# Tile 0 cross-attention scores computed ahead of time into the h_psum banks

A Trainium2 kernel in raw Bass, reviewed for correctness before it was run.

## The reference

~~~python
import math
import jax, jax.numpy as jnp
from jax import lax
import numpy as np
D_MODEL = 1024
BATCH = 1
SEQ = 256
DEPTH = 1
HEAD_DIM = 64
N_HEADS_MOBA = 8
N_HEADS_FOX = 8
MOBA_WIDTH = N_HEADS_MOBA * HEAD_DIM
FOX_WIDTH = N_HEADS_FOX * HEAD_DIM
MIX_WIDTH = MOBA_WIDTH + FOX_WIDTH
IN_WIDTH = 3 * MOBA_WIDTH + 3 * FOX_WIDTH + N_HEADS_FOX
MOBA_BLOCK = 256
MOBA_TOPK = 3
MOBA_QCHUNK = 64
FOX_QBLOCK = 128
N_BUCKETS = 32
MAX_DISTANCE = 128
N_MEM = 256
XATTN_HEADS = 4
XATTN_HEAD_DIM = D_MODEL // XATTN_HEADS
PEER_HEADS = 8
PEER_NKEYS = 128
PEER_N_EXPERTS = PEER_NKEYS * PEER_NKEYS
PEER_TOPK = 16
PEER_DKEY = 128
PEER_TOKEN_CHUNK = 128
EPS = 1e-6
NEG_INF = -1e30
kernel_name = "hymba_moba_fox_peer_layer"
def rmsnorm(x, g):
    xf = x.astype(jnp.float32)
    y = xf * lax.rsqrt(jnp.mean(xf * xf, axis=-1, keepdims=True) + EPS)
    return (y * g.astype(jnp.float32)).astype(x.dtype)
def t5_bucket(dist):
    max_exact = N_BUCKETS // 2
    d = jnp.maximum(dist, 0)
    df = jnp.maximum(d, 1).astype(jnp.float32)
    large = max_exact + (jnp.log(df / max_exact) / math.log(MAX_DISTANCE / max_exact)
                         * (N_BUCKETS - max_exact)).astype(jnp.int32)
    large = jnp.minimum(large, N_BUCKETS - 1)
    return jnp.where(d < max_exact, d, large)
def moba_attention(q, k, v, rel_bias):
    B, S, H, Dh = q.shape
    scale = Dh ** -0.5
    pad = (-S) % MOBA_BLOCK
    kp = jnp.pad(k, ((0, 0), (0, pad), (0, 0), (0, 0)))
    vp = jnp.pad(v, ((0, 0), (0, pad), (0, 0), (0, 0)))
    nblk = (S + pad) // MOBA_BLOCK
    kk = min(MOBA_TOPK, nblk)
    kh = kp.reshape(B, nblk, MOBA_BLOCK, H, Dh).transpose(0, 3, 1, 2, 4)
    vh = vp.reshape(B, nblk, MOBA_BLOCK, H, Dh).transpose(0, 3, 1, 2, 4)
    kmean = jnp.mean(kh.astype(jnp.float32), axis=3).astype(q.dtype)
    nq = S // MOBA_QCHUNK
    qc = q.reshape(B * nq, MOBA_QCHUNK, H, Dh)
    b_idx = jnp.repeat(jnp.arange(B, dtype=jnp.int32), nq)
    c_idx = jnp.tile(jnp.arange(nq, dtype=jnp.int32), B)
    head_ix = jnp.arange(H)
    offs = jnp.arange(MOBA_BLOCK, dtype=jnp.int32)
    blk = jnp.arange(nblk, dtype=jnp.int32)
    def one_chunk(args):
        qb, b, c = args
        kb, vb, km = kh[b], vh[b], kmean[b]
        t = c * MOBA_QCHUNK + jnp.arange(MOBA_QCHUNK, dtype=jnp.int32)
        i = (c * MOBA_QCHUNK) // MOBA_BLOCK
        bs = jnp.einsum('qhd,hnd->qhn', qb, km).astype(jnp.float32)
        bs = jnp.where(blk[None, None, :] < i, bs, NEG_INF)
        _, sel = lax.top_k(bs, kk)
        sel_valid = jnp.arange(kk)[None, None, :] < i
        ks = kb[head_ix[None, :, None], sel]
        vs = vb[head_ix[None, :, None], sel]
        s_sel = jnp.einsum('qhd,qhrld->qhrl', qb, ks).astype(jnp.float32) * scale
        kpos_sel = sel[..., None] * MOBA_BLOCK + offs
        bias_sel = rel_bias[t5_bucket(t[:, None, None, None] - kpos_sel),
                            head_ix[None, :, None, None]].astype(jnp.float32)
        s_sel = jnp.where(sel_valid[..., None], s_sel + bias_sel, NEG_INF)
        ko = lax.dynamic_index_in_dim(kb, i, axis=1, keepdims=False)
        vo = lax.dynamic_index_in_dim(vb, i, axis=1, keepdims=False)
        s_own = jnp.einsum('qhd,hld->qhl', qb, ko).astype(jnp.float32) * scale
        dist_own = t[:, None] - (i * MOBA_BLOCK + offs)[None, :]
        bias_own = rel_bias[t5_bucket(dist_own)].astype(jnp.float32).transpose(0, 2, 1)
        s_own = jnp.where((dist_own >= 0)[:, None, :], s_own + bias_own, NEG_INF)
        qn = qb.shape[0]
        logits = jnp.concatenate([s_sel.reshape(qn, H, kk * MOBA_BLOCK), s_own], axis=-1)
        p = jax.nn.softmax(logits, axis=-1).astype(v.dtype)
        p_sel = p[..., :kk * MOBA_BLOCK].reshape(qn, H, kk, MOBA_BLOCK)
        p_own = p[..., kk * MOBA_BLOCK:]
        return (jnp.einsum('qhrl,qhrld->qhd', p_sel, vs)
                + jnp.einsum('qhl,hld->qhd', p_own, vo))
    out = lax.map(one_chunk, (qc, b_idx, c_idx))
    return out.reshape(B, S, H, Dh)
def forgetting_attention(q, k, v, f_logit):
    B, S, H, Dh = q.shape
    scale = Dh ** -0.5
    c = jnp.cumsum(jax.nn.log_sigmoid(f_logit.astype(jnp.float32)), axis=1)
    cT = c.transpose(0, 2, 1)
    nqb = S // FOX_QBLOCK
    qb = q.reshape(B, nqb, FOX_QBLOCK, H, Dh).transpose(1, 0, 2, 3, 4)
    cb = c.reshape(B, nqb, FOX_QBLOCK, H).transpose(1, 0, 3, 2)
    kpos = jnp.arange(S, dtype=jnp.int32)
    def one_block(args):
        qq, cq, j = args
        s = jnp.einsum('bqhd,bkhd->bhqk', qq, k).astype(jnp.float32) * scale
        decay = cq[..., None] - cT[:, :, None, :]
        tpos = j * FOX_QBLOCK + jnp.arange(FOX_QBLOCK, dtype=jnp.int32)
        mask = kpos[None, :] <= tpos[:, None]
        s = jnp.where(mask, s + decay, NEG_INF)
        p = jax.nn.softmax(s, axis=-1).astype(v.dtype)
        return jnp.einsum('bhqk,bkhd->bqhd', p, v)
    out = lax.map(one_block, (qb, cb, jnp.arange(nqb, dtype=jnp.int32)))
    return out.transpose(1, 0, 2, 3, 4).reshape(B, S, H, Dh)
def hybrid_mixer(h, w_in, b_forget, rel_bias, g_moba_out, g_fox_out, w_out):
    B, S, _ = h.shape
    proj = h @ w_in
    cuts = np.cumsum([MOBA_WIDTH] * 3 + [FOX_WIDTH] * 3).tolist()
    qm, km, vm, qf, kf, vf, fl = jnp.split(proj, cuts, axis=-1)
    hd = lambda a, n: a.reshape(B, S, n, HEAD_DIM)
    o_a = moba_attention(hd(qm, N_HEADS_MOBA), hd(km, N_HEADS_MOBA), hd(vm, N_HEADS_MOBA), rel_bias)
    o_b = forgetting_attention(hd(qf, N_HEADS_FOX), hd(kf, N_HEADS_FOX), hd(vf, N_HEADS_FOX),
                               fl + b_forget)
    o = jnp.concatenate([rmsnorm(o_a.reshape(B, S, MOBA_WIDTH), g_moba_out),
                         rmsnorm(o_b.reshape(B, S, FOX_WIDTH), g_fox_out)], axis=-1)
    return o @ w_out
def memory_cross_attention(h, mem_n, w_q, w_k, w_v, w_o):
    B, S, _ = h.shape
    M = mem_n.shape[1]
    q = (h @ w_q).reshape(B, S, XATTN_HEADS, XATTN_HEAD_DIM)
    k = (mem_n @ w_k).reshape(B, M, XATTN_HEADS, XATTN_HEAD_DIM)
    v = (mem_n @ w_v).reshape(B, M, XATTN_HEADS, XATTN_HEAD_DIM)
    s = jnp.einsum('bshd,bmhd->bhsm', q, k).astype(jnp.float32) * XATTN_HEAD_DIM ** -0.5
    p = jax.nn.softmax(s, axis=-1).astype(v.dtype)
    o = jnp.einsum('bhsm,bmhd->bshd', p, v).reshape(B, S, D_MODEL)
    return o @ w_o
def peer_ffn(h, w_query, sub_keys_1, sub_keys_2, expert_down, expert_up):
    B, S, D = h.shape
    T = B * S
    hc = h.reshape(T // PEER_TOKEN_CHUNK, PEER_TOKEN_CHUNK, D)
    half = PEER_DKEY // 2
    def one_chunk(xc):
        C = xc.shape[0]
        qr = (xc @ w_query).reshape(C, PEER_HEADS, 2, half)
        s1 = jnp.einsum('chd,hnd->chn', qr[:, :, 0], sub_keys_1).astype(jnp.float32)
        s2 = jnp.einsum('chd,hnd->chn', qr[:, :, 1], sub_keys_2).astype(jnp.float32)
        v1, i1 = lax.top_k(s1, PEER_TOPK)
        v2, i2 = lax.top_k(s2, PEER_TOPK)
        cand = (v1[..., :, None] + v2[..., None, :]).reshape(C, PEER_HEADS, PEER_TOPK * PEER_TOPK)
        cand_idx = (i1[..., :, None] * PEER_NKEYS + i2[..., None, :]).reshape(
            C, PEER_HEADS, PEER_TOPK * PEER_TOPK)
        top_s, pos = lax.top_k(cand, PEER_TOPK)
        eidx = jnp.take_along_axis(cand_idx, pos, axis=-1)
        g = jax.nn.softmax(top_s, axis=-1)
        u = expert_down[eidx]
        a = jax.nn.gelu(jnp.einsum('cd,chkd->chk', xc, u).astype(jnp.float32), approximate=False)
        vv = expert_up[eidx]
        return jnp.einsum('chk,chkd->cd', (g * a).astype(vv.dtype), vv)
    return lax.map(one_chunk, hc).reshape(B, S, D)
def setup_inputs(seed: int = 0) -> dict:
    key = jax.random.key(seed)
    ks = jax.random.split(key, 24)
    nrm = lambda k, shape, s: jax.random.normal(k, shape, jnp.float32) * s
    gain = lambda k, shape: 1.0 + 0.01 * jax.random.normal(k, shape, jnp.float32)
    L = DEPTH
    return {
        "x": nrm(ks[0], (BATCH, SEQ, D_MODEL), 1.0),
        "mem": nrm(ks[1], (BATCH, N_MEM, D_MODEL), 1.0),
        "norm_mix": gain(ks[2], (L, D_MODEL)),
        "w_in": nrm(ks[3], (L, D_MODEL, IN_WIDTH), D_MODEL ** -0.5),
        "b_forget": 2.0 + 0.1 * jax.random.normal(ks[4], (L, N_HEADS_FOX), jnp.float32),
        "rel_bias": nrm(ks[5], (N_BUCKETS, N_HEADS_MOBA), 0.5),
        "g_moba_out": gain(ks[6], (L, MOBA_WIDTH)),
        "g_fox_out": gain(ks[7], (L, FOX_WIDTH)),
        "w_out": nrm(ks[8], (L, MIX_WIDTH, D_MODEL), MIX_WIDTH ** -0.5),
        "norm_xattn": gain(ks[9], (L, D_MODEL)),
        "norm_mem": gain(ks[10], (L, D_MODEL)),
        "w_xq": nrm(ks[11], (L, D_MODEL, D_MODEL), D_MODEL ** -0.5),
        "w_xk": nrm(ks[12], (L, D_MODEL, D_MODEL), D_MODEL ** -0.5),
        "w_xv": nrm(ks[13], (L, D_MODEL, D_MODEL), D_MODEL ** -0.5),
        "w_xo": nrm(ks[14], (L, D_MODEL, D_MODEL), D_MODEL ** -0.5),
        "norm_ffn": gain(ks[15], (L, D_MODEL)),
        "w_peer_query": nrm(ks[16], (L, D_MODEL, PEER_HEADS * PEER_DKEY), D_MODEL ** -0.5),
        "peer_subkeys_1": nrm(ks[17], (L, PEER_HEADS, PEER_NKEYS, PEER_DKEY // 2), (PEER_DKEY // 2) ** -0.5),
        "peer_subkeys_2": nrm(ks[18], (L, PEER_HEADS, PEER_NKEYS, PEER_DKEY // 2), (PEER_DKEY // 2) ** -0.5),
        "peer_expert_down": nrm(ks[19], (L, PEER_N_EXPERTS, D_MODEL), D_MODEL ** -0.5),
        "peer_expert_up": nrm(ks[20], (L, PEER_N_EXPERTS, D_MODEL), PEER_HEADS ** -0.5),
        "norm_final": gain(ks[21], (D_MODEL,)),
    }
def reference(x, mem, norm_mix, w_in, b_forget, rel_bias, g_moba_out, g_fox_out, w_out,
              norm_xattn, norm_mem, w_xq, w_xk, w_xv, w_xo, norm_ffn, w_peer_query,
              peer_subkeys_1, peer_subkeys_2, peer_expert_down, peer_expert_up, norm_final):
    for l in range(DEPTH):
        h = rmsnorm(x, norm_mix[l])
        x = x + hybrid_mixer(h, w_in[l], b_forget[l], rel_bias, g_moba_out[l], g_fox_out[l], w_out[l])
        h = rmsnorm(x, norm_xattn[l])
        mem_n = rmsnorm(mem, norm_mem[l])
        x = x + memory_cross_attention(h, mem_n, w_xq[l], w_xk[l], w_xv[l], w_xo[l])
        h = rmsnorm(x, norm_ffn[l])
        x = x + peer_ffn(h, w_peer_query[l], peer_subkeys_1[l], peer_subkeys_2[l],
                         peer_expert_down[l], peer_expert_up[l])
    return rmsnorm(x, norm_final)
_drawn_inputs = setup_inputs
def setup_inputs(seed=0):
    import zlib
    import numpy as np
    out = dict(_drawn_inputs(seed))
    spreads = {}
    factors = {'norm_mix': 3.129,
     'g_moba_out': 5.164,
     'g_fox_out': 5.415,
     'norm_xattn': 8.0,
     'norm_mem': 8.0,
     'norm_ffn': 35.944,
     'norm_final': 30.019}
    for name, (base, spread) in spreads.items():
        noise = np.random.default_rng([zlib.crc32(name.encode()), seed]).standard_normal(out[name].shape)
        drawn = base * np.exp(spread * noise) if base else spread * noise
        out[name] = __import__('jax').numpy.asarray(drawn.astype(out[name].dtype))
    for name, factor in factors.items():
        out[name] = (out[name] * factor).astype(out[name].dtype)
    return out
~~~

## The kernel before

This version passed the check below.

Parts that the change does not touch are left out, as marked.

~~~python
import math
from contextlib import ExitStack
import numpy as np
import concourse.bass as bass
from concourse import mybir
P = 128
D = 1024
SEQ = 256
T = SEQ // P
M = 256
KC = D // P
HD = 64
NH = 8
BLK = 512
XH_N, XHD = 4, 256
PH, PK = 8, 16
NKEY = 128
N_BUCKETS, MAX_DISTANCE = 32, 128
EPS = 1e-6
NEG = -1e30
W_SLOTS = 6
HC = BLK // 2
U = 2
DEPTH = 3
GPH = PK // U
GPT = PH * GPH
FDIST = 384
# ... lines 28 to 41 left out
def hybrid_layer(nc, A, out, bias_scratch):
    f32, i32, u32, f32r = mybir.dt.float32, mybir.dt.int32, mybir.dt.uint32, mybir.dt.float32r
    ALU, ACT, AX = mybir.AluOpType, mybir.ActivationFunctionType, mybir.AxisListType
# ... lines 45 to 50 left out
    BN = {key: n for n, key in enumerate(blocks)}
    halves = [(name, b, i) for name, b in blocks if name in ("w_xk", "w_xv", "w_in") for i in range(2)]
    HN = {key: q for q, key in enumerate(halves)}
    def heads(t, lo, hi):
# ... lines 55 to 57 left out
        for h in range(lo, hi):
            out += [("PT", t, h)]
            if h + 2 < hi:
                out += [("S", t, h + 2)]
# ... lines 62 to 64 left out
    def xheads(t):
        out = [("xS", t, 0), ("xS", t, 1)]
        for h in range(XH_N):
            out += [("xnorm", t, h), ("xPT", t, h)]
            if h + 2 < XH_N:
                out += [("xS", t, h + 2)]
            if h > 0:
                out += [("xO", t, h - 1)]
        return out + [("xO", t, XH_N - 1)]
    ROOT_AT = 14
    def half_job(q):
        name, b, i = halves[q]
        return {"w_xk": ("mK", b, i), "w_xv": ("mV", b, i), "w_in": ("winv" if i == 0 else "wina", b, i)}[name]
    def projections(lo, hi):
        out = []
        for q in range(lo, hi):
            out += [("split", q + 2, 0)] if q + 2 < len(halves) else []
            out += [half_job(q)]
        return out
    main = [("root_m", 0, 0), ("scale_m", 0, 0), ("root_m", 0, 1), ("scale_m", 0, 1), ("gains", 0, 0),
            ("memT", 0, 0), ("memT", 0, 1), ("memT", 1, 0), ("memT", 1, 1), ("m_parts", 0, 0),
            ("m_parts", 1, 0), ("split", 0, 0), ("split", 1, 0), ("bias", 0, 0), ("root_h", 0, 0), ("root_h", 1, 0),
            ("scale_h", 0, 0), ("scale_h", 1, 0), half_job(0)]
    main += [("hT", t, i) for t in range(T) for i in range(2)] + [("split", 2, 0)] + projections(1, 2)
    main += projections(2, 3) + [("h_parts", 0, 0), ("h_parts", 1, 0), ("f_parts", 0, 0)]
    main += projections(3, 8) + [("forget", 0, 0)]
    main += projections(8, 10) + [("fsum", 0, 0)] + projections(10, len(halves))
    main += heads(0, 0, 2 * NH) + [("o_out", 0, 0), ("o_out", 0, 1), ("o_root", 0, 0), ("o_root", 0, 1)]
    main += [("S", 1, 0), ("S", 1, 1), ("skT", 0, 0), ("skT", 0, 1), ("o_scale", 0, 0)] + heads(1, 0, NH)[2:]
    main += [("oT", 0, 0), ("oT", 0, 1), ("wout", 0, 0), ("wout", 0, 1)]
    fox = heads(1, NH, 2 * NH)
    main += fox[:ROOT_AT] + [("root_x", 0, 0)] + fox[ROOT_AT:ROOT_AT + 6] + [("scale_x", 0, 0)] + fox[ROOT_AT + 6:]
    main += [("o_out", 1, 0), ("o_out", 1, 1), ("o_root", 1, 0), ("o_root", 1, 1)]
    main += [("xT", 0, 0), ("xT", 0, 1), ("xq", 0, 0), ("xq", 0, 1), ("o_scale", 1, 0)]
    xh = xheads(0)
    main += xh[:2] + [("oT", 1, 0), ("oT", 1, 1)] + xh[2:]
    main += [("sqrt_table", 0, 0), ("xo", 0, 0), ("xo", 0, 1), ("root_p", 0, 0), ("wout", 1, 0), ("scale_p", 0, 0), ("y_start", 0, 0),
             ("pT", 0, 0), ("pT", 0, 1), ("start", 0, 0), ("wq_first", 0, 0), ("sc_first", 0, 0),
             ("sc_first", 0, 1), ("top", 0, 0), ("wout", 1, 1), ("wq", 0, 0), ("sc", 0, 0), ("sc", 0, 1)]
    slots = [(0, ("wq", 0, 1)), (3, ("sc", 0, 2)), (3, ("sc", 0, 3)),
             (5, ("root_x", 1, 0)), (6, ("scale_x", 1, 0)), (7, ("xT", 1, 0)), (7, ("xT", 1, 1)),
             (10, ("xq", 1, 0)), (13, ("xq", 1, 1))]
    for h in range(XH_N):
        slots += [(17 + 4 * h, ("xS", 1, h)), (20 + 4 * h, ("xnorm", 1, h)), (21 + 4 * h, ("xPT", 1, h)),
                  (24 + 4 * h, ("xO", 1, h))]
    slots += [(39, ("xo", 1, 0)), (42, ("xo", 1, 1)), (44, ("root_p", 1, 0)), (45, ("scale_p", 1, 0)),
              (46, ("pT", 1, 0)), (46, ("pT", 1, 1)), (49, ("wq", 1, 0)), (52, ("sc", 1, 0)), (52, ("sc", 1, 1)),
              (54, ("wq", 1, 1)), (57, ("sc", 1, 2)), (57, ("sc", 1, 3))]
    OWN = ("root_x", "scale_x", "xnorm", "root_p", "scale_p")
    LAG = 2
    def after_group(g, products):
        if products:
            own = [(at, i, st) for i, (at, st) in enumerate(slots) if at == g]
            own.sort(key=lambda e: (e[2][0] in ("xPT",), e[1]))
        else:
            own = [(at, i, st) for i, (at, st) in enumerate(slots)
                   if (at if st[0] in OWN else at + LAG) == g]
            own.sort(key=lambda e: (e[2][0] in ("xPT",), e[1]))
        return [st for _, _, st in own]
    def block_heads(t, b):
        return range(1 if t == 0 and b == 0 else 4 * b, 4 * b + 4)
    TOP_AT = {1: "keys", 2: "sums", 3: "experts"}
    ordered = main + [st for g in range(GPT) for st in after_group(g, True)]
    v_jobs = [st for st in ordered if st[0] in ("gains", "memT", "hT", "forget", "skT", "winv", "S", "oT", "wout",
                                                "xT", "xO", "xo", "pT")]
    a_jobs = [st for st in ordered if st[0] in ("bias", "mK", "mV", "wina", "PT", "xS", "xPT", "xq", "wq", "sc",
                                                "wq_first", "sc_first")]
    VN = {key: n for n, key in enumerate(v_jobs)}
    AN = {key: n for n, key in enumerate(a_jobs)}
    ctx = ExitStack()
    with ctx:
        def sb(name, shape, dt=f32):
            return ctx.enter_context(nc.sbuf_tensor(name, shape, dt))
        def pb(name, shape, dt=f32):
            return ctx.enter_context(nc.psum_tensor(name, shape, dt))
        def sem(name):
            return ctx.enter_context(nc.semaphore(name))
        first = ExitStack()
        with first:
            W_r, SPARE_r, QKVB_r, XH_r, SG_r = [
                first.enter_context(nc.sbuf_tensor(name + "_r", shape, f32r))
                for name, shape in (("weights", [P, W_SLOTS, KC * BLK]), ("spare", [P, 4, D]), ("qkvb", [P, 8, D]),
                                    ("x_and_h", [P, T, 2, D]), ("scaled_gffn", [P, 2, D]))]
        W = sb("weights", [P, W_SLOTS, KC * BLK])
        SPARE = sb("spare", [P, 4, D])
        QKVB = sb("qkvb", [P, 8, D])
        XH = sb("x_and_h", [P, T, 2, D])
        SG = sb("scaled_gffn", [P, 2, D])
        Q = QKVB[:, 0:2, :].rearrange("p t (c x) -> p t c x", c=KC)
        K = QKVB[:, 2:4, :].rearrange("p t (c x) -> p t c x", c=KC)
        V = QKVB[:, 4:6, :]
        B = QKVB[:, 6:8, :].rearrange("p a (h x) -> p (a h) x", h=4)
        X = [XH[:, t, 0, :] for t in range(T)]
        HTpage = [XH[:, t, 1, :] for t in range(T)]
        HT = [h.rearrange("p (c x) -> p c x", c=KC) for h in HTpage]
        KM = sb("mem_k", [P, KC, M])
        VM = sb("mem_v", [P, 2, D])
        XS = SG[:, 0, :]
        XQ = XS[:, :].rearrange("p (c x) -> p c x", c=KC)
        gffn = SG[:, 1, :]
        ident = sb("ident", [P, P])
        FM = sb("fox_mask", [P, SEQ])
        Ssb = sb("s_sb", [P, 2, SEQ])
        Pr = sb("probs", [P, 2, SEQ])
        PT = sb("probs_t", [P, 2, SEQ])
# ... lines 170 to 198 left out
        IDX = sb("expert_idx", [P, 3, PK])
        GATE = sb("gates", [P, 3, PK])
# ... lines 201 to 209 left out
        DN = [QKVB[:, i, :] for i in range(DEPTH * U)]
        UPB = [SPARE[:, i, :] for i in range(4)]
# ... lines 212 to 217 left out
        SALL = [XH[:, 0, :, :].rearrange("p a x -> p (a x)"), W[:, wslot("w_xq", 1), 0:2 * D]]
        QR = [XS[:, :].rearrange("p (h x) -> p h x", h=PH),
# ... lines 220 to 224 left out
        YS = X
# ... lines 226 to 234 left out
        vb = [pb(f"v_bank{i}", [P, BLK]) for i in range(2)]
        ab = [pb(f"a_bank{i}", [P, BLK]) for i in range(2)]
        y = pb("y", [P, D])
        hp = pb("h_psum", [P, D])
        v_full, v_free = sem("v_full"), sem("v_free")
        a_full, a_free = sem("a_full"), sem("a_free")
        ld_x = [sem(f"ld_x{t}") for t in range(T)]
        ld_early = sem("ld_early")
        ld_mem = [sem(f"ld_mem{m}") for m in range(2)]
        ld_gain, ld_sk, ld_rel, ld_wf, ld_gffn, ld_gfin = (sem("ld_gain"), sem("ld_sk"), sem("ld_rel"),
                                                           sem("ld_wf"), sem("ld_gffn"), sem("ld_gfin"))
        w_full = [sem(f"w_full{i}") for i in range(W_SLOTS)]
        id_ready, fm_ready, rel_one, io_ready = sem("id_ready"), sem("fm_ready"), sem("rel_one"), sem("io_ready")
        pool_ch, eps_ready = sem("pool_ch"), sem("eps_ready")
        sum_done = sem("sum_done")
        sq_done = sem("sq_done")
        xs_done = sem("xs_done")
        brow_out, ld_bias = sem("brow_out"), sem("ld_bias")
        fz, fe, fe1, fl, nc_ready = sem("fz"), sem("fe"), sem("fe1"), sem("fl"), sem("nc_ready")
        high_ready, low_ready = sem("high_ready"), sem("low_ready")
        mh_ready, ml_ready, hh_ready, hl_ready = sem("mh_ready"), sem("ml_ready"), sem("hh_ready"), sem("hl_ready")
        p_ready, o_full = sem("p_ready"), sem("o_full")
        o_raw = sem("o_raw")
        xmax, xp = sem("xmax"), sem("xp")
        top_in, top_exp, idx_ready = sem("top_in"), sem("top_e"), sem("idx_ready")
        go_dn = [sem(f"go_dn{i}") for i in range(DEPTH)]
        go_up = [sem(f"go_up{i}") for i in range(DEPTH)]
        dn_in = [sem(f"dn_in{i}") for i in range(DEPTH * U)]
        up_in = [sem(f"up_in{i}") for i in range(DEPTH * U)]
        dot_done, gelu_done, diag_done, up_used = (sem("dot_done"), sem("gelu_done"), sem("diag_done"),
                                                   sem("up_used"))
        dve_ch = sem("dve_ch")
        w_done, hp_ready, top_ch = sem("w_done"), sem("hp_ready"), sem("top_ch")
        y_out, out_ready, out_done = sem("y_out"), sem("out_ready"), sem("out_done")
        roots = [st for st in ordered if st[0] in ("root_m", "root_h", "o_root", "root_x", "root_p")]
        roots += [("root_y", 0, 0), ("root_y", 1, 0)]
        SQ = {key: n + 1 for n, key in enumerate(roots)}
        scales = [st for st in main + [st for _, st in slots]
                  if st[0] in ("scale_m", "scale_h", "o_scale", "scale_x", "scale_p")]
        XN = {key: n + 1 for n, key in enumerate(scales)}
        SN = {key[1:]: n for n, key in enumerate(st for st in main if st[0] == "S")}
        def col(name, t, i):
            return {"root_m": i, "root_h": 2 + t, "o_root": 4 + 2 * t + i, "root_x": 8 + 2 * t,
                    "root_p": 9 + 2 * t, "root_y": 12 + t}[name]
        MEM = [Q[:, m, :, :].rearrange("p c x -> p (c x)") for m in range(2)]
        MEMT = [K[:, m, :, :] for m in range(2)]
# ... lines 281 to 286 left out
        def _(sp):
            def used_up(name, b):
                if name == "w_out":
                    return v_full, VN[("wout", 1, b)] + 1
                return a_full, AN[({"w_xk": "mK", "w_xv": "mV", "w_in": "wina"}[name], b, 1)] + 1
            def load_block(n):
                name, b = blocks[n]
# ... lines 294 to 312 left out
            for n in range(2, W_SLOTS):
                load_block(n)
            sp.wait_ge(a_free, AN[("bias", 0, 0)] + 1)
            sp.dma_start(bias_scratch, brow.unsqueeze(1).broadcast_to([NH, P, FDIST])).then_inc(brow_out, 16)
            load_block(W_SLOTS)
# ... lines 318 to 322 left out
            for n in range(W_SLOTS + 1, len(blocks)):
                if n == BN[("w_peer_query", 0)]:
                    sp.wait_ge(a_full, AN[("wina", 5, 1)] + 1)
                    sp.wait_ge(v_full, VN[("winv", 5, 0)] + 1)
                    sp.dma_start(wq_early, A["w_peer_query"][0].rearrange("(k p) c -> p k c", p=P)[:, :, 0:BLK])\
# ... lines 328 to 374 left out
        LOOP_LO, LOOP_HI = PH // 3, PH // 3 + (PH - 2) // 3
# ... lines 376 to 383 left out
        def _(act):
# ... lines 385 to 389 left out
            def root(key, src, junk, width):
                norm_n[0] += 1
                n = col(*key)
                nc.scalar.activation(junk, src, ACT.Square, accum_out=stat[:, n:n + 1]).then_inc(sum_done, 1)
                act.wait_ge(sum_done, norm_n[0])
                nc.scalar.activation(stat[:, n:n + 1], stat[:, n:n + 1], ACT.Sqrt, bias=eps[:, 0:1],
                                     scale=1.0 / width).then_inc(sq_done, 1)
            def job(key):
                act.wait_ge(a_full, AN[key] + 1)
                return ab[AN[key] % 2]
            def step(name, t, i):
                key = (name, t, i)
                if name == "top":
                    top_softmax(0)
                    act.wait_ge(idx_ready, 1)
                    for g in range(3):
                        stage_down(g)
                    act.wait_ge(a_full, AN[("wq", 0, 0)] + 1)
                    for g in range(2):
                        stage_up(g)
# ... lines 410 to 416 left out
                elif name == "bias":
                    src = job(key)
                    act.copy(brow, src[0:NH, 0:FDIST]).then_inc(a_free, 1)
                elif name == "mK":
                    src = job(key)
                    act.copy(KM[:, 4 * t + 2 * i:4 * t + 2 * i + 2, :],
                             src[:, :].rearrange("p (c x) -> p c x", c=2)).then_inc(a_free, 1)
                elif name == "mV":
                    src = job(key)
                    act.copy(VM[:, :, t * BLK + i * HC:t * BLK + (i + 1) * HC],
                             src[:, :].rearrange("p (m c) -> p m c", m=2)).then_inc(a_free, 1)
                elif name == "m_parts":
                    act.wait_ge(v_free, VN[("memT", t, 1)] + 1)
# ... lines 430 to 433 left out
                elif name == "split":
# ... lines 435 to 437 left out
                    if t >= 2:
                        used = half_job(t - 2)
                        act.wait_ge(v_full if used[0] == "winv" else a_full,
                                    (VN if used[0] == "winv" else AN)[used] + 1)
                    act.copy(WH_r[t % 2], half_block(t, W)).then_inc(high_ready, 1)
                elif name == "sqrt_table":
# ... lines 444 to 447 left out
                elif name == "fsum":
# ... lines 449 to 451 left out
                    nc.scalar.activation(small[:, 2, :], small[:, 2, :], ACT.Ln).then_inc(fl, 1)
                elif name == "wina":
                    src, b = job(key), t
                    if b in (2, 5):
                        act.copy(V[:, :, (b // 3) * BLK + HC:(b // 3 + 1) * BLK],
                                 src[:, :].rearrange("p (t c) -> p t c", t=T)).then_inc(a_free, 1)
                    else:
                        dst = (Q if b % 3 == 0 else K)[:, :, (b // 3) * 4 + 2:(b // 3) * 4 + 4, :]
                        act.mul(dst.rearrange("p t c x -> p c t x"),
                                src[:, :].rearrange("p (c t x) -> p c t x", c=2, t=2),
                                HD ** -0.5 if b % 3 == 0 else 1.0).then_inc(a_free, 1)
                elif name == "S":
                    n, nk = SN[(t, i)], (t + 1) * P
                    act.wait_ge(v_free, VN[key] + 1)
                    if n >= 2:
                        prev = [k for k, v in SN.items() if v == n - 2][0]
                        act.wait_ge(a_full, AN[("PT",) + prev] + 1)
                    nc.scalar.activation(Pr[:, n % 2, 0:nk], Ssb[:, n % 2, 0:nk], ACT.Exp,
                                         bias=nmx[:, n % 2:n % 2 + 1], scale=-1.0,
                                         accum_out=rsum[:, t, i:i + 1]).then_inc(p_ready, 1)
                elif name == "PT":
                    src, n, nk = job(key), SN[(t, i)], (t + 1) * P
                    act.copy(PT[:, n % 2, 0:nk], src[:, 0:nk]).then_inc(a_free, 1)
                elif name == "o_root":
                    act.wait_ge(o_raw, 2 * t + i + 1)
                    root(key, HTpage[t][:, i * BLK:(i + 1) * BLK], QKVB[:, t, i * BLK:(i + 1) * BLK], BLK)
                elif name == "root_x":
                    act.wait_ge(v_free, VN[("wout", t, 1)] + 1)
                    root(key, X[t], XS[:, :], D)
                elif name == "xq":
                    src = job(key)
                    act.mul(XQ[:, 4 * i:4 * i + 4, :], src[:, :].rearrange("p (c x) -> p c x", c=4),
                            XHD ** -0.5).then_inc(a_free, 1)
                elif name == "xS":
                    n = t * XH_N + i
                    src = job(key)
                    act.wait_ge(xmax, n + 1)
                    nc.scalar.activation(Pr[:, n % 2, :], src[:, 0:M], ACT.Exp, bias=nmx[:, n % 2:n % 2 + 1],
                                         accum_out=xsum[:, n % 2:n % 2 + 1]).then_inc(a_free, 1)
                elif name == "xPT":
                    src = job(key)
                    act.copy(PT[:, i % 2, :], src[:, 0:M]).then_inc(a_free, 1)
                elif name == "root_p":
                    act.wait_ge(v_free, VN[("xo", t, 1)] + 1)
                    root(key, X[t], XS[:, :], D)
                elif name in ("wq", "wq_first"):
                    src = job(key)
                    if t == 0:
                        act.wait_ge(hp_ready, 1)
                    hs = block_heads(t, i) if name == "wq" else range(1)
                    lo, hi = hs[0], hs[-1] + 1
                    act.copy(QR[t][:, lo:hi, :], src[:, (lo - 4 * i) * P:(hi - 4 * i) * P]
                             .rearrange("p (c x) -> p c x", x=P)).then_inc(a_free, 1)
                elif name in ("sc", "sc_first"):
                    src = job(key)
                    dst = SALL[t].rearrange("p (h s x) -> p h s x", s=2, x=NKEY)
                    b = i // 2
                    hs = block_heads(t, b) if name == "sc" else range(1)
                    lo, hi = hs[0], hs[-1] + 1
                    act.copy(dst[:, lo:hi, i % 2, :], src[:, (lo - 4 * b) * NKEY:(hi - 4 * b) * NKEY]
                             .rearrange("p (h x) -> p h x", x=NKEY)).then_inc(a_free, 1)
            def top_softmax(H):
                act.wait_ge(top_in, H + 1)
                nc.scalar.activation(texp[:], tv[:], ACT.Exp, bias=tneg[:, 0:1], accum_out=tsum[:, 0:1])\
                    .then_inc(top_exp, 1)
            def stage_down(rest):
# ... lines 518 to 562 left out
        def _(dve):
            chain = [0]
            def link(ins):
                ins.then_inc(dve_ch, 1)
                chain[0] += 1
                dve.wait_ge(dve_ch, chain[0])
            def job(key):
                dve.wait_ge(v_full, VN[key] + 1)
                return vb[VN[key] % 2]
# ... lines 572 to 582 left out
            def step(name, t, i):
# ... lines 584 to 586 left out
                elif name == "top":
                    dve.wait_ge(io_ready, 1)
                    dve.wait_ge(a_free, AN[("sc_first", 0, 1)] + 1)
                    for part in TOP_AT.values():
                        top_part(part, 0, 0, static_scores(0))
# ... lines 592 to 641 left out
                elif name == "winv":
# ... lines 643 to 646 left out
                    else:
                        dst = (Q if b % 3 == 0 else K)[:, :, (b // 3) * 4:(b // 3) * 4 + 2, :]
                        nc.vector.tensor_scalar(dst.rearrange("p t c x -> p c t x"),
                                                src[:, :].rearrange("p (c t x) -> p c t x", c=2, t=2),
                                                HD ** -0.5 if b % 3 == 0 else 1.0, None, ALU.mult)\
                            .then_inc(v_free, 1)
                elif name == "S":
                    n, nk = SN[(t, i)], (t + 1) * P
                    src = job(key)
                    if n == 0:
                        dve.wait_ge(ld_bias, 16 * NH)
                        dve.wait_ge(fm_ready, 1)
                    if n >= 2:
                        dve.wait_ge(p_ready, n - 1)
                    add = B[:, i, SEQ - nk:SEQ] if i < NH else FM[:, SEQ - nk:SEQ]
                    nc.vector.tensor_tensor_reduce(out=Ssb[:, n % 2, 0:nk], in0=src[:, 0:nk], in1=add,
                                                   scale=-1.0, scalar=3e38, op0=ALU.add, op1=ALU.min,
                                                   accum_out=nmx[:, n % 2:n % 2 + 1]).then_inc(v_free, 1)
                elif name == "o_out":
                    if i == 0:
# ... lines 667 to 674 left out
                elif name == "o_scale":
                    for g in range(2):
                        r = rstd(("o_root", t, g))
                        part = HTpage[t][:, g * BLK:(g + 1) * BLK]
                        ins = nc.vector.tensor_scalar(part, part, r, None, ALU.mult)
                        if g == 0:
                            link(ins)
                        else:
                            ins.then_inc(xs_done, 1)
                elif name == "oT":
                    gained(key, i, HT[t], 8)
                elif name in ("wout", "xo"):
                    src = job(key)
                    part = X[t][:, i * BLK:(i + 1) * BLK]
                    nc.vector.tensor_tensor(part, src[:, :], part, ALU.add).then_inc(v_free, 1)
                elif name == "scale_x":
                    r = rstd(("root_x", t, 0))
                    nc.vector.tensor_scalar(XS[:, :], X[t], r, None, ALU.mult).then_inc(xs_done, 1)
                elif name == "xT":
                    gained(key, i, HT[t], 16)
                elif name == "xS":
                    n = t * XH_N + i
                    dve.wait_ge(a_full, AN[key] + 1)
                    nc.vector.tensor_reduce(nmx[:, n % 2:n % 2 + 1], ab[AN[key] % 2][:, 0:M], AX.X,
                                            ALU.max, negate=True).then_inc(xmax, 1)
                elif name == "xnorm":
                    n = t * XH_N + i
                    dve.wait_ge(a_free, AN[("xS", t, i)] + 1)
                    link(nc.vector.reciprocal(xinv[:, n % 2:n % 2 + 1], xsum[:, n % 2:n % 2 + 1]))
                    nc.vector.tensor_scalar(Pr[:, n % 2, :], Pr[:, n % 2, :], xinv[:, n % 2:n % 2 + 1], None,
                                            ALU.mult).then_inc(xp, 1)
                elif name == "xO":
                    src = job(key)
                    nc.vector.tensor_copy(XQ[:, 2 * i:2 * i + 2, :],
                                          src[:, 0:2 * P].rearrange("p (c x) -> p c x", c=2)).then_inc(v_free, 1)
                elif name == "scale_p":
                    r = rstd(("root_p", t, 0))
                    dve.wait_ge(ld_gffn, 16)
                    nc.vector.scalar_tensor_tensor(out=XS[:, :], in0=X[t], scalar=r, in1=gffn[:, :],
                                                   op0=ALU.mult, op1=ALU.mult).then_inc(xs_done, 1)
                elif name == "pT":
                    src = job(key)
                    nc.vector.tensor_copy(HT[t][:, 4 * i:4 * i + 4, :],
                                          src[:, :].rearrange("p (c x) -> p c x", c=4)).then_inc(v_free, 1)
            top_n = [0]
            def t_mark(ins):
# ... lines 721 to 725 left out
            def top_keys(scores):
                top_n[0] = 0
                after(t_mark(nc.vector.tensor_copy(sc[:, :, :].rearrange("p a x -> p (a x)"), scores)))
                for rnd in range(2):
                    lo = 8 * rnd
                    m = [t_mark(nc.vector.max(kv[:, s, lo:lo + 8], sc[:, s, :])) for s in range(2)]
                    for s in range(2):
                        after(m[s])
                        last = t_mark(nc.vector.max_index(ku[:, s, lo:lo + 8], kv[:, s, lo:lo + 8], sc[:, s, :]))
                    if rnd == 0:
                        for s in range(2):
                            last = t_mark(nc.vector.match_replace(sc[:, s, :], kv[:, s, 0:8], sc[:, s, :], -3e38))
                    after(last)
                t_mark(nc.vector.tensor_copy(kf[:, :, :], ku[:, :, :]))
# ... lines 740 to 797 left out
            def start_tile(t):
                nc.vector.tensor_copy(hp[:, :], XS[:, :]).then_inc(hp_ready, 1)
                dve.wait_ge(hp_ready, t + 1)
            def finish(t, rows):
# ... lines 802 to 808 left out
            for g in range(GPT):
                H = g // GPH
# ... lines 811 to 813 left out
                if g % GPH == 0 and H + 1 in scores_from:
                    dve.wait_ge(a_free, AN[scores_from[H + 1]] + 1)
                top_part(TOP_AT.get(g % GPH), H + 1, (H + 1) % 3, static_scores(H + 1))
            start_tile(1)
            dve.wait_ge(up_used, GPT)
            nc.vector.tensor_copy(YS[0], y[:, :]).then_inc(y_out, 1)
            finish(0, YS[0])
            dve.wait_ge(a_free, AN[("sc", 1, 3)] + 1)
            with dve.Fori(LOOP_LO, LOOP_HI) as m:
                for j in range(3):
# ... lines 824 to 834 left out
        def _(pe):
# ... lines 836 to 840 left out
            def a_job(key):
                n = AN[key]
                if n >= 2:
                    pe.wait_ge(a_free, n - 1)
                return ab[n % 2]
            def weights(name, b):
# ... lines 847 to 849 left out
            def transposes(key, rows, half):
# ... lines 851 to 854 left out
                ins.then_inc(v_full, 1)
            def product(bank, lo, n, lhs, rhs, chunks=KC):
                for k in range(chunks):
                    ins = nc.tensor.matmul(bank[:, lo:lo + n], lhs(k), rhs(k), start=(k == 0), stop=(k == chunks - 1))
# ... lines 859 to 884 left out
            def step(name, t, i):
# ... lines 886 to 900 left out
                elif name == "bias":
                    pe.wait_ge(ld_rel, 32)
                    bank = a_job(key)
                    nc.tensor.matmul(bank[0:NH, 0:FDIST], relb[:, :], onehot, start=True, stop=True)\
                        .then_inc(a_full, 1)
                elif name == "mK":
                    pe.wait_ge(ml_ready, 2)
                    half_product(a_job(key), HN[("w_xk", t, i)], mem_high, mem_low, False).then_inc(a_full, 1)
                elif name == "mV":
                    half_product(a_job(key), HN[("w_xv", t, i)], mem_high, mem_low, True).then_inc(a_full, 1)
                elif name == "forget":
                    pe.wait_ge(hl_ready, T + 1)
# ... lines 913 to 919 left out
                elif name == "S":
                    if SN[(t, i)] == 0:
                        pe.wait_ge(a_free, AN[("wina", 5, 1)] + 1)
                        pe.wait_ge(v_free, VN[("winv", 5, 0)] + 1)
                        pe.wait_ge(nc_ready, 1)
# ... lines 925 to 932 left out
                    ins.then_inc(v_full, 1)
                elif name == "PT":
                    n = SN[(t, i)]
                    pe.wait_ge(p_ready, n + 1)
                    bank = a_job(key)
                    for j in range(t + 1):
                        ins = nc.tensor.transpose(bank[:, j * P:(j + 1) * P], Pr[:, n % 2, j * P:(j + 1) * P],
                                                  ident[:, :])
                    ins.then_inc(a_full, 1)
                elif name == "O":
                    n = SN[(t, i)]
                    pe.wait_ge(a_free, AN[("PT", t, i)] + 1)
                    if t and i % NH == 0:
                        pe.wait_ge(o_raw, 2 * (t - 1) + i // NH + 1)
                    for j in range(t + 1):
                        ins = nc.tensor.matmul(y[:, i * HD:(i + 1) * HD], PT[:, n % 2, j * P:(j + 1) * P],
                                               V[:, j, i * HD:(i + 1) * HD], start=(j == 0), stop=(j == t))
                    if i % NH == NH - 1:
                        ins.then_inc(o_full, 1)
                elif name == "oT":
                    pe.wait_ge(xs_done, XN[("o_scale", t, 0)])
                    transposes(key, HTpage[t], i)
                elif name == "wout":
                    w = weights("w_out", i)
                    pe.wait_ge(v_free, VN[("oT", t, 1)] + 1)
                    bank = v_job(key)
                    product(bank, 0, BLK, lambda k: HT[t][:, k, :], lambda k: w[:, k, :]).then_inc(v_full, 1)
                elif name == "xT":
                    pe.wait_ge(xs_done, XN[("scale_x", t, 0)])
                    transposes(key, XS, i)
                elif name == "xq":
                    w = weights("w_xq", i)
                    pe.wait_ge(v_free, VN[("xT", t, 1)] + 1)
                    bank = a_job(key)
                    for c in range(4):
                        ins = product(bank, c * P, P, lambda k: w[:, k, c * P:(c + 1) * P], lambda k: HT[t][:, k, :])
                    ins.then_inc(a_full, 1)
                elif name == "xS":
                    pe.wait_ge(a_free, AN[("xq", t, 1)] + 1)
                    bank = a_job(key)
                    product(bank, 0, M, lambda j: XQ[:, 2 * i + j, :], lambda j: KM[:, 2 * i + j, :], 2)\
                        .then_inc(a_full, 1)
                elif name == "xPT":
                    n = t * XH_N + i
                    pe.wait_ge(xp, n + 1)
                    bank = a_job(key)
                    for j in range(2):
                        ins = nc.tensor.transpose(bank[:, j * P:(j + 1) * P], Pr[:, n % 2, j * P:(j + 1) * P],
                                                  ident[:, :])
                    ins.then_inc(a_full, 1)
                elif name == "xO":
                    pe.wait_ge(a_free, AN[("xPT", t, i)] + 1)
                    bank = v_job(key)
                    for c in range(2):
                        cc = i * XHD + c * P
                        ins = product(bank, c * P, P, lambda j: VM[:, j, cc:cc + P],
                                      lambda j: PT[:, i % 2, j * P:(j + 1) * P], 2)
                    ins.then_inc(v_full, 1)
                elif name == "xo":
                    w = weights("w_xo", i)
                    pe.wait_ge(v_free, VN[("xO", t, XH_N - 1)] + 1)
                    bank = v_job(key)
                    product(bank, 0, BLK, lambda k: XQ[:, k, :], lambda k: w[:, k, :]).then_inc(v_full, 1)
                elif name == "pT":
                    pe.wait_ge(xs_done, XN[("scale_p", t, 0)])
                    transposes(key, XS, i)
                elif name == "y_start":
                    pe.wait_ge(v_free, VN[("xo", t, 1)] + 1)
                    y_start(t)
                elif name in ("wq", "wq_first"):
                    if t == 0 and i == 0:
                        w = wq_early
                        pe.wait_ge(ld_early, 16)
                    else:
                        w = weights("w_peer_query", i)
                    pe.wait_ge(v_free, VN[("pT", t, 1)] + 1)
                    bank = a_job(key)
                    for h in block_heads(t, i) if name == "wq" else range(1):
                        c = h - 4 * i
                        ins = product(bank, c * P, P, lambda k: w[:, k, c * P:(c + 1) * P], lambda k: HT[t][:, k, :])
                    ins.then_inc(a_full, 1)
                elif name in ("sc", "sc_first"):
                    quad, lo = i // 2, (i % 2) * HD
                    pe.wait_ge(a_free, AN[("wq" if name == "sc" else "wq_first", t, quad)] + 1)
                    bank = a_job(key)
                    for h in block_heads(t, quad) if name == "sc" else range(1):
                        hh = h - 4 * quad
                        ins = nc.tensor.matmul(bank[:, hh * NKEY:(hh + 1) * NKEY], QR[t][lo:lo + HD, h, :],
                                               skT[lo:lo + HD, h, :], start=True, stop=True)
                    ins.then_inc(a_full, 1)
            def y_start(t):
                for b in range(2):
# ... lines 1025 to 1050 left out
INPUTS = ["x", "mem", "norm_mix", "w_in", "b_forget", "rel_bias", "g_moba_out", "g_fox_out", "w_out", "norm_xattn",
          "norm_mem", "w_xq", "w_xk", "w_xv", "w_xo", "norm_ffn", "w_peer_query", "peer_subkeys_1",
          "peer_subkeys_2", "peer_expert_down", "peer_expert_up", "norm_final"]
def kernel(**inputs):
# ... lines 1055 to 1061 left out
    for key, a in arrays.items():
        aps[key[3:]] = nc.dram_tensor(key, a.shape, mybir.dt.from_np(a.dtype), kind="ExternalInput").ap()
    out = nc.dram_tensor("out", (1, SEQ, D), mybir.dt.float32, kind="ExternalOutput").ap()
    bias_scratch = nc.dram_tensor("bias_scratch", (NH, P, FDIST), mybir.dt.float32).ap()
# ... lines 1066 to 1069 left out
~~~

## The change

The four cross-attention score products of tile 0 are issued back to back, right after the query projection, into `hp`. That PSUM tensor is idle until `start_tile(0)`. Each head gets its own 256 columns, so the PE no longer interleaves score products with transposes in the two `ab` banks. DVE takes the row maximum and ACT the exponential directly from `hp`, synchronised by the new `early_full` and `early_exp`, while tile 1 keeps the old path.

~~~diff
--- before.py
+++ after.py
@@ -96,9 +96,9 @@
     main += fox[:ROOT_AT] + [("root_x", 0, 0)] + fox[ROOT_AT:ROOT_AT + 6] + [("scale_x", 0, 0)] + fox[ROOT_AT + 6:]
     main += [("o_out", 1, 0), ("o_out", 1, 1), ("o_root", 1, 0), ("o_root", 1, 1)]
     main += [("xT", 0, 0), ("xT", 0, 1), ("xq", 0, 0), ("xq", 0, 1), ("o_scale", 1, 0)]
     xh = xheads(0)
-    main += xh[:2] + [("oT", 1, 0), ("oT", 1, 1)] + xh[2:]
+    main += [("xS_early", 0, h) for h in range(XH_N)] + xh[:2] + [("oT", 1, 0), ("oT", 1, 1)] + xh[2:]
     main += [("sqrt_table", 0, 0), ("xo", 0, 0), ("xo", 0, 1), ("root_p", 0, 0), ("wout", 1, 0), ("scale_p", 0, 0), ("y_start", 0, 0),
              ("pT", 0, 0), ("pT", 0, 1), ("start", 0, 0), ("wq_first", 0, 0), ("sc_first", 0, 0),
              ("sc_first", 0, 1), ("top", 0, 0), ("wout", 1, 1), ("wq", 0, 0), ("sc", 0, 0), ("sc", 0, 1)]
     slots = [(0, ("wq", 0, 1)), (3, ("sc", 0, 2)), (3, ("sc", 0, 3)),
@@ -126,9 +126,9 @@
     TOP_AT = {1: "keys", 2: "sums", 3: "experts"}
     ordered = main + [st for g in range(GPT) for st in after_group(g, True)]
     v_jobs = [st for st in ordered if st[0] in ("gains", "memT", "hT", "forget", "skT", "winv", "S", "oT", "wout",
                                                 "xT", "xO", "xo", "pT")]
-    a_jobs = [st for st in ordered if st[0] in ("bias", "mK", "mV", "wina", "PT", "xS", "xPT", "xq", "wq", "sc",
+    a_jobs = [st for st in ordered if st[:2] != ("xS", 0) and st[0] in ("bias", "mK", "mV", "wina", "PT", "xS", "xPT", "xq", "wq", "sc",
                                                 "wq_first", "sc_first")]
     VN = {key: n for n, key in enumerate(v_jobs)}
     AN = {key: n for n, key in enumerate(a_jobs)}
     ctx = ExitStack()
@@ -255,8 +255,9 @@
         mh_ready, ml_ready, hh_ready, hl_ready = sem("mh_ready"), sem("ml_ready"), sem("hh_ready"), sem("hl_ready")
         p_ready, o_full = sem("p_ready"), sem("o_full")
         o_raw = sem("o_raw")
         xmax, xp = sem("xmax"), sem("xp")
+        early_full, early_exp = sem("early_full"), sem("early_exp")
         top_in, top_exp, idx_ready = sem("top_in"), sem("top_e"), sem("idx_ready")
         go_dn = [sem(f"go_dn{i}") for i in range(DEPTH)]
         go_up = [sem(f"go_up{i}") for i in range(DEPTH)]
         dn_in = [sem(f"dn_in{i}") for i in range(DEPTH * U)]
@@ -483,12 +484,12 @@
                     act.mul(XQ[:, 4 * i:4 * i + 4, :], src[:, :].rearrange("p (c x) -> p c x", c=4),
                             XHD ** -0.5).then_inc(a_free, 1)
                 elif name == "xS":
                     n = t * XH_N + i
-                    src = job(key)
+                    src, freed = (hp[:, i * M:(i + 1) * M], early_exp) if t == 0 else (job(key), a_free)
                     act.wait_ge(xmax, n + 1)
                     nc.scalar.activation(Pr[:, n % 2, :], src[:, 0:M], ACT.Exp, bias=nmx[:, n % 2:n % 2 + 1],
-                                         accum_out=xsum[:, n % 2:n % 2 + 1]).then_inc(a_free, 1)
+                                         accum_out=xsum[:, n % 2:n % 2 + 1]).then_inc(freed, 1)
                 elif name == "xPT":
                     src = job(key)
                     act.copy(PT[:, i % 2, :], src[:, 0:M]).then_inc(a_free, 1)
                 elif name == "root_p":
@@ -693,14 +694,19 @@
                 elif name == "xT":
                     gained(key, i, HT[t], 16)
                 elif name == "xS":
                     n = t * XH_N + i
-                    dve.wait_ge(a_full, AN[key] + 1)
-                    nc.vector.tensor_reduce(nmx[:, n % 2:n % 2 + 1], ab[AN[key] % 2][:, 0:M], AX.X,
+                    if t == 0:
+                        dve.wait_ge(early_full, i + 1)
+                        src = hp[:, i * M:(i + 1) * M]
+                    else:
+                        dve.wait_ge(a_full, AN[key] + 1)
+                        src = ab[AN[key] % 2][:, 0:M]
+                    nc.vector.tensor_reduce(nmx[:, n % 2:n % 2 + 1], src, AX.X,
                                             ALU.max, negate=True).then_inc(xmax, 1)
                 elif name == "xnorm":
                     n = t * XH_N + i
-                    dve.wait_ge(a_free, AN[("xS", t, i)] + 1)
+                    dve.wait_ge(*((early_exp, i + 1) if t == 0 else (a_free, AN[("xS", t, i)] + 1)))
                     link(nc.vector.reciprocal(xinv[:, n % 2:n % 2 + 1], xsum[:, n % 2:n % 2 + 1]))
                     nc.vector.tensor_scalar(Pr[:, n % 2, :], Pr[:, n % 2, :], xinv[:, n % 2:n % 2 + 1], None,
                                             ALU.mult).then_inc(xp, 1)
                 elif name == "xO":
@@ -966,9 +972,13 @@
                     bank = a_job(key)
                     for c in range(4):
                         ins = product(bank, c * P, P, lambda k: w[:, k, c * P:(c + 1) * P], lambda k: HT[t][:, k, :])
                     ins.then_inc(a_full, 1)
-                elif name == "xS":
+                elif name == "xS_early":
+                    pe.wait_ge(a_free, AN[("xq", t, 1)] + 1)
+                    product(hp, i * M, M, lambda j: XQ[:, 2 * i + j, :], lambda j: KM[:, 2 * i + j, :], 2)\
+                        .then_inc(early_full, 1)
+                elif name == "xS" and t > 0:
                     pe.wait_ge(a_free, AN[("xq", t, 1)] + 1)
                     bank = a_job(key)
                     product(bank, 0, M, lambda j: XQ[:, 2 * i + j, :], lambda j: KM[:, 2 * i + j, :], 2)\
                         .then_inc(a_full, 1)
~~~

## The check

The check is the build for the chip, then a run in the instruction-level simulator with its race detector on. The run must end, and the outputs must be finite and agree with the reference within bounds. The ways it can end:

A. it passes
B. a data race: two accesses to the same memory (SBUF, PSUM or DRAM) that nothing orders, a PSUM bank conflict among them
C. a semaphore race: a wait that different increments can meet, or an increment or clear that is not ordered with a wait and can change what the wait sees
D. deadlock or hang: instructions wait on each other for ever, whether the build finds the cycle, the simulator stops, or the run times out
E. NaN or inf turns up in an output or on the way
F. wrong values: finite, but they differ from the reference by more than the check allows
G. a read of memory that was never written or still holds another tile's data, or an access out of bounds
H. the build refuses the kernel: no space, an operand or instruction that the hardware rules do not allow, or a check of the builder such as low-precision accumulation
I. the chip stops the program with an error

## The review, before the run

**PSUM layout of `hp`, the riskiest part.** `hp = pb("h_psum", [P, D])` holds 1024 fp32 per partition, which is two 2 KiB banks. `product(hp, i * M, M, ...)` with M = 256 puts heads 0 and 1 in the first bank and heads 2 and 3 in the second. The byte ranges are disjoint, but the banks are shared.

The PE issues all four products with only `pe.wait_ge(a_free, AN[("xq", t, 1)] + 1)`, which is already satisfied after head 0. DVE starts on head 0 at `dve.wait_ge(early_full, i + 1)`, that is at count 1. By then the PE has gone on to two fp32 matmuls into columns 256..511 of the same bank. Nothing orders the DVE read of `hp[:, 0:256]` against that write, on all 128 partitions.

DVE has nothing left to do before this point. `o_scale(1)` depends on `o_root`, which ACT issues before `xq`, so the two accesses should overlap in time as well.

A second pair follows. ACT's Exp on head 0 waits only for `xmax` 1. DVE's reduce of head 1 waits only for `early_full` 2. Both read the first bank with no order between them. Heads 2 and 3 repeat this in the second bank: after `xmax` 3, ACT reads head 2 while DVE may go on to head 3, depending on the steps between.

The Trainium skill's page "PSUM — Partial Sum Buffer" says that two engines on one bank and quadrant collide even at disjoint columns, reads against reads included.

The old path avoided this. Each score used a whole `ab` bank, and ACT read it only after DVE's `xmax`. The `O` heads are also kept apart per bank of `y`, by `o_full` and `o_raw`.

**Accumulation bits.** Each head's group finishes before the next `start=True` in its bank, so no partial sum is lost.

**`hp` reuse.** `start_tile(0)` writes all of `hp` from DVE. Before that, DVE has waited for `early_full` 4 and, in `xnorm(0,3)`, for `early_exp` 4. Every PE write and ACT read is therefore behind it. Tile 1 stays on `ab`, so tile 0's `h` in `hp` survives.

**Semaphore counts.**
- `early_full` gets 4 increments from the PE only, and the waits are 1..4.
- `early_exp` gets 4 from ACT only, and the waits are 1..4.
- `a_jobs` drops the four `("xS", 0, h)` entries. PE, ACT and DVE all drop their use of them, and the conditional expressions do not evaluate `AN[key]` when t is 0. A lookup in omitted code would be a KeyError; none is visible.

**Deadlock.** PE `oT(1)` needs `xs_done` from `o_scale(1)`, which DVE runs before `xS`. `xPT(0,0)` needs `xp` 1 and an `ab` bank already freed by `xq`. No cycle is visible.

**SBUF reuse.**
- `Pr`: ACT's `xPT(h)` waits on the PE transposes before Exp of head h+2 overwrites the slot.
- `nmx`: `xnorm(h)` waits for Exp h before DVE writes the maximum of head h+2.
- `xsum`: Exp h+2 waits for the `xmax` that follows the linked reciprocal of head h.
- `PT`: PE runs `xO(h)` before `xPT(h+2)`, so the ACT copy is ordered.
- `XQ`: every early product precedes PE `xO(0,0)`, whose `v_full` gates the DVE overwrite.

**First use of `nmx` and `Pr`.** The early products wait for `a_free` of `xq(0,1)`, which comes after the last self-attention Exp and PT copy on ACT.

**Shapes and numerics.** The last slice is 768:1024, inside `hp`. Each product covers 256 columns and does not cross a bank. The arithmetic is unchanged, and all columns read have been written.

**Least trusted place.** `xS_early` packs two heads into each bank and signals after each head. Waiting for both heads of a bank would remove only the PE overlap. The ACT and DVE reads would still need an order.

Chances: A 0.28, B 0.62, C 0.01, D 0.02, E 0.01, F 0.02, G 0.01, H 0.02, I 0.01

Forecast: B

## The result

The version failed with a data race.

~~~text
PsumBankConflict: PSUM bank conflict (core 0): DVE READ(h_psum) and the earlier PE WRITE(h_psum) both use PSUM bank 6, partitions 0-31, and nothing orders them: the earlier instruction is PE instruction #1270 and engine DVE is only synchronized with PE instructions through #1268. Two engines may not access one 2048-byte PSUM bank within the same 32-partition quadrant at the same time, reads included and whether or not their bytes overlap (here partitions 0-127 on PE and 0-127 on DVE): the bank is one single-ported RAM per partition and the hardware does not arbitrate. On trn2 the NEFF runs to completion and NRT reports TRAINIUM_NC_ERROR_TYPE_PSUM_COLLISION (NRT_EXEC_COMPLETED_WITH_ERR, code 1004), a colliding read can return corrupted data and a colliding Activation or DVE write is mostly dropped; measured for every pairing of a PE write, an Activation read or write and a DVE read or write in one block, clean across quadrants and across banks. Order the two with a semaphore wait, or put them on different banks. (neuron-cc's scheduler fences such pairs, in a pass concourse does not run; Tile serializes the accesses to each PSUM bank.)
Prior Instruction I-5027 :  PE Matmult out=[dt.float32@h_psum_set+256:[[1024, 128], [1, 256]]] in=[dt.float32@mem_k_set+768:[[2048, 128], [1, 256]], dt.float32@scaled_gffn_set+384:[[2048, 128], [1, 128]]] start_tensor_calc=False stop_tensor_calc=True tile_size=(128, 128) tile_position=(0, 0)  update:S[early_full]++1
Current Instruction I-1556 : DVE TensorReduce wait:S[early_full]>=1 out=[dt.float32@neg_max_set:[[2, 128], [1, 1]]] in=[dt.float32@h_psum_set:[[1024, 128], [1, 256]]] op=AluOpType.max axis=AxisListType.X negate=True  update:S[xmax]++1
~~~

## The repair

A later version passed the same check. Against the failing version:

~~~diff
--- before.py
+++ after.py
@@ -230,18 +230,19 @@
         MH_r = QKVB_r[:, 0:2, :]
         M_whole, ML_r = QKVB[:, 2:4, :], QKVB_r[:, 2:4, :]
         def half_block(q, of):
             wname, b, half = halves[q]
             return of[:, wslot(wname, b), :].rearrange("p (k c) -> p k c", k=KC)[:, :, half * HC:(half + 1) * HC]
         vb = [pb(f"v_bank{i}", [P, BLK]) for i in range(2)]
         ab = [pb(f"a_bank{i}", [P, BLK]) for i in range(2)]
         y = pb("y", [P, D])
         hp = pb("h_psum", [P, D])
+        early_bank = [of[:, b * BLK:b * BLK + M] for of in (hp, y) for b in range(2)]
         v_full, v_free = sem("v_full"), sem("v_free")
         a_full, a_free = sem("a_full"), sem("a_free")
         ld_x = [sem(f"ld_x{t}") for t in range(T)]
         ld_early = sem("ld_early")
         ld_mem = [sem(f"ld_mem{m}") for m in range(2)]
         ld_gain, ld_sk, ld_rel, ld_wf, ld_gffn, ld_gfin = (sem("ld_gain"), sem("ld_sk"), sem("ld_rel"),
                                                            sem("ld_wf"), sem("ld_gffn"), sem("ld_gfin"))
         w_full = [sem(f"w_full{i}") for i in range(W_SLOTS)]
         id_ready, fm_ready, rel_one, io_ready = sem("id_ready"), sem("fm_ready"), sem("rel_one"), sem("io_ready")
@@ -479,19 +480,19 @@
                 elif name == "root_x":
                     act.wait_ge(v_free, VN[("wout", t, 1)] + 1)
                     root(key, X[t], XS[:, :], D)
                 elif name == "xq":
                     src = job(key)
                     act.mul(XQ[:, 4 * i:4 * i + 4, :], src[:, :].rearrange("p (c x) -> p c x", c=4),
                             XHD ** -0.5).then_inc(a_free, 1)
                 elif name == "xS":
                     n = t * XH_N + i
-                    src, freed = (hp[:, i * M:(i + 1) * M], early_exp) if t == 0 else (job(key), a_free)
+                    src, freed = (early_bank[i], early_exp) if t == 0 else (job(key), a_free)
                     act.wait_ge(xmax, n + 1)
                     nc.scalar.activation(Pr[:, n % 2, :], src[:, 0:M], ACT.Exp, bias=nmx[:, n % 2:n % 2 + 1],
                                          accum_out=xsum[:, n % 2:n % 2 + 1]).then_inc(freed, 1)
                 elif name == "xPT":
                     src = job(key)
                     act.copy(PT[:, i % 2, :], src[:, 0:M]).then_inc(a_free, 1)
                 elif name == "root_p":
                     act.wait_ge(v_free, VN[("xo", t, 1)] + 1)
                     root(key, X[t], XS[:, :], D)
@@ -691,19 +692,19 @@
                 elif name == "scale_x":
                     r = rstd(("root_x", t, 0))
                     nc.vector.tensor_scalar(XS[:, :], X[t], r, None, ALU.mult).then_inc(xs_done, 1)
                 elif name == "xT":
                     gained(key, i, HT[t], 16)
                 elif name == "xS":
                     n = t * XH_N + i
                     if t == 0:
                         dve.wait_ge(early_full, i + 1)
-                        src = hp[:, i * M:(i + 1) * M]
+                        src = early_bank[i]
                     else:
                         dve.wait_ge(a_full, AN[key] + 1)
                         src = ab[AN[key] % 2][:, 0:M]
                     nc.vector.tensor_reduce(nmx[:, n % 2:n % 2 + 1], src, AX.X,
                                             ALU.max, negate=True).then_inc(xmax, 1)
                 elif name == "xnorm":
                     n = t * XH_N + i
                     dve.wait_ge(*((early_exp, i + 1) if t == 0 else (a_free, AN[("xS", t, i)] + 1)))
                     link(nc.vector.reciprocal(xinv[:, n % 2:n % 2 + 1], xsum[:, n % 2:n % 2 + 1]))
@@ -969,19 +970,20 @@
                 elif name == "xq":
                     w = weights("w_xq", i)
                     pe.wait_ge(v_free, VN[("xT", t, 1)] + 1)
                     bank = a_job(key)
                     for c in range(4):
                         ins = product(bank, c * P, P, lambda k: w[:, k, c * P:(c + 1) * P], lambda k: HT[t][:, k, :])
                     ins.then_inc(a_full, 1)
                 elif name == "xS_early":
                     pe.wait_ge(a_free, AN[("xq", t, 1)] + 1)
-                    product(hp, i * M, M, lambda j: XQ[:, 2 * i + j, :], lambda j: KM[:, 2 * i + j, :], 2)\
+                    pe.wait_ge(o_raw, 2 * T)
+                    product(early_bank[i], 0, M, lambda j: XQ[:, 2 * i + j, :], lambda j: KM[:, 2 * i + j, :], 2)\
                         .then_inc(early_full, 1)
                 elif name == "xS" and t > 0:
                     pe.wait_ge(a_free, AN[("xq", t, 1)] + 1)
                     bank = a_job(key)
                     product(bank, 0, M, lambda j: XQ[:, 2 * i + j, :], lambda j: KM[:, 2 * i + j, :], 2)\
                         .then_inc(a_full, 1)
                 elif name == "xPT":
                     n = t * XH_N + i
                     pe.wait_ge(xp, n + 1)
~~~

## Which parts matter

Each of these was run through the same check:

- only the part of the repair at lines 239 to 239 (from `v_full, v_free = sem("v_full"), sem("v_free")`) of the failing version: failed with a data race, as before
- the repair without its part at lines 488 to 488 (from `src, freed = (hp[:, i * M:(i + 1) * M], early_exp) if t == 0 else (job`) of the failing version: read memory that it had not written, or went out of bounds ("RuntimeError: Attempt to read data for psum tensor h_psum (id: 6) accessed memory that's uninitialized")
- the repair without its part at lines 700 to 700 (from `src = hp[:, i * M:(i + 1) * M]`) of the failing version: read memory that it had not written, or went out of bounds ("RuntimeError: Attempt to read data for psum tensor h_psum (id: 6) accessed memory that's uninitialized")

## Why

**The fault.** `hp = pb("h_psum", [P, D])` is 1024 fp32 per partition, which is two PSUM banks of 512 columns. The change writes `product(hp, i * M, M, ...)` with M = 256. Heads 0 and 1 therefore share the first bank, and heads 2 and 3 share the second.

The PE's only wait per head is `pe.wait_ge(a_free, AN[("xq", t, 1)] + 1)`. It is met before head 0, so the PE goes straight on to head 1. DVE waits with `dve.wait_ge(early_full, i + 1)`, which is 1 for head 0, and then reduces `hp[:, 0:256]`. Nothing orders that read against head 1's write.

**How the message follows.** The prior instruction writes `h_psum_set+256` from `scaled_gffn_set+384` and `mem_k_set+768`. These are chunk 3 of `XQ` (3 × 128) and of `KM` (3 × 256). With `2 * i + j` that is i = 1, j = 1, the last matmul of head 1. The current instruction is the DVE reduction with `wait:S[early_full]>=1` on columns 0..255, so it is head 0.

DVE is ordered after PE instruction #1268. That fits the last matmul of head 0, which brings `early_full` to 1. Instruction #1270 lies two later, so it is unordered. The bytes are disjoint, but the check goes by bank and quadrant.

**A second pair, not reported.** ACT's Exp of head 0 waits for `xmax` 1, while DVE's reduction of head 1 waits only for `early_full` 2. Both read the first bank. The code shows no order between them, but the run stopped earlier, so this pair is not run.

**The repair.** `early_bank` gives each head the first 256 columns of its own bank: two banks of `hp` and two of `y`. Three uses move to it: the PE's `product(early_bank[i], 0, M, ...)`, the DVE source and the ACT source.

Within one bank the accesses now form a single chain: PE write, `early_full`, DVE reduction, `xmax`, ACT Exp. The PE's next head lands in another bank, and so does DVE's next reduction. This cures both pairs by layout; it does not merely quiet the check.

The part runs agree:
- The list alone changes nothing, because nothing uses it, and the race stays.
- Without the ACT line, ACT would read head 1 at `hp[:, 256:512]`, which the repaired PE code does not write. The run stopped on an uninitialised read of `h_psum`.
- Without the DVE line, the same holds for the reduction, with the same message.

So both consumers must move with the producer.

**The borrowed `y`.** `y` holds tile 1's attention output until DVE has taken it out, and `pe.wait_ge(o_raw, 2 * T)` waits for the fourth such step. The code suggests the order already existed. ACT's `o_root` for (1, 1) waits for `o_raw` 4 and stands before `xq` in `main`, and the PE waits for `a_free` of `xq`. The repair without this wait is not run. Later, `y_start(0)` waits for `v_free` of `xo(0,1)`, which DVE gives after `xnorm(0,3)` waited for `early_exp` 4.

**Not involved.** The `a_jobs` filter, the new semaphores and their counts, and the `xnorm` wait are the same in the later version that passed.

**Not settled.** Whether the ACT and DVE pair would have been reported next, whether the `o_raw` wait is needed, and any repair that keeps two heads in a bank with more waits: all not run.

## On a chip

Yes, if the accesses overlap in time, which is likely since the PE issues head 1 right behind head 0. By the Trainium skill's page "PSUM — Partial Sum Buffer", the hardware does not arbitrate: the run ends with status 1004 and the colliding read mostly returns wrong data, here a row maximum. This kernel was not run on a chip.

## The review in hindsight

The review was right and chose the right letter. The deciding step was to convert columns to banks, "two 2 KiB banks", and then to ask what the PE does after the first increment: "By then the PE has gone on to two fp32 matmuls into columns 256..511 of the same bank." That is the pair in the tool's message: head 1 on the PE, head 0 on DVE.

It also saw that the old path had kept one score per `ab` bank, and that waiting for both heads of a bank would leave the ACT and DVE reads unordered. The repair's one head per bank answers both.

One place was left half open: for heads 2 and 3 it wrote "depending on the steps between". The printed `xheads` settles it. DVE runs `xS` 2, `xnorm` 1, `xS` 3, and the wait on ACT in `xnorm` 1 is for `early_exp` 2. So nothing there orders the reduction of head 3 after Exp of head 2. This does not affect the forecast.

## What to carry to other kernels

When work moves into a larger PSUM tensor, convert every slice to 2 KiB banks: disjoint columns of one bank, in the same 32-partition quadrant, still conflict between engines when nothing orders them, reads against reads included, as the Trainium skill's page "PSUM — Partial Sum Buffer" states. A semaphore raised after a slice orders the producer's work up to that slice, not what follows it; look at what the producer and the other reader do next in the same bank. Giving each slice its own bank removed the race here, and the part runs show that each reader must move with the writer.
